# Down projection of the two FFNs: the 64-row tail pair of the first three block products computed with paired half-array matmuls, with matching changes to loads, padding, step order and semaphore counts

A Trainium2 kernel in raw Bass, reviewed for correctness before it was run.

## The reference

~~~python
import math
import jax, jax.numpy as jnp
from jax import lax
import numpy as np
D_MODEL = 1024
BATCH = 1
SEQ = 1024
DEPTH = 1
HEAD_DIM = 64
POOL_WINDOWS = (2, 4, 8, 16)
POOL_GROUP_DIM = D_MODEL // 16
POOL_DIM = len(POOL_WINDOWS) * POOL_GROUP_DIM
ATTN_GROUPS = ((128, 1), (512, 4), (2048, 16))
N_ATTN_HEADS = (D_MODEL - POOL_DIM) // HEAD_DIM
HEADS_PER_GROUP = N_ATTN_HEADS // len(ATTN_GROUPS)
ATTN_DIM = N_ATTN_HEADS * HEAD_DIM
D_MIX = POOL_DIM + ATTN_DIM
D_IN = POOL_DIM + 3 * ATTN_DIM
D_FF = 64 * int(math.ceil(8 * D_MODEL / (3 * 64)))
RMS_EPS = 1e-6
kernel_name = "hymba_pool_dilated_alibi_macaron"
def alibi_slopes():
    s = np.array([2.0 ** (-8.0 * (i + 1) / N_ATTN_HEADS) for i in range(N_ATTN_HEADS)], np.float32)
    return jnp.asarray(s)
def rmsnorm(x, g):
    xf = x.astype(jnp.float32)
    y = xf * lax.rsqrt(jnp.mean(xf * xf, axis=-1, keepdims=True) + RMS_EPS)
    return (y * g.astype(jnp.float32)).astype(x.dtype)
def swiglu(h, w_gate, w_up, w_down):
    return (jax.nn.silu(h @ w_gate) * (h @ w_up)) @ w_down
def pool_mixer(u, w_lin, scale):
    B, S, _ = u.shape
    G = len(POOL_WINDOWS)
    uf = u.astype(jnp.float32).reshape(B, S, G, POOL_GROUP_DIM)
    csum = jnp.concatenate([jnp.zeros((B, 1, G, POOL_GROUP_DIM), jnp.float32),
                            jnp.cumsum(uf, axis=1)], axis=1)
    t = jnp.arange(S)
    outs = []
    for g, w in enumerate(POOL_WINDOWS):
        lo = jnp.clip(t - w // 2, 0, S)
        hi = jnp.clip(t - w // 2 + w, 0, S)
        cg = csum[:, :, g]
        win_sum = jnp.take(cg, hi, axis=1) - jnp.take(cg, lo, axis=1)
        mean = win_sum / (hi - lo).astype(jnp.float32)[None, :, None]
        outs.append(mean - uf[:, :, g])
    y = jnp.stack(outs, axis=2).astype(u.dtype)
    y = jnp.einsum('bsgc,gce->bsge', y, w_lin)
    return y.reshape(B, S, POOL_DIM) * scale
def dilated_window_attention(q, k, v, window, dilation, slopes):
    B, S, H, Dh = q.shape
    n_side = (window // 2) // dilation
    blk = n_side
    L = S // dilation
    nb = -(-L // blk)
    Lp = nb * blk
    def to_sub(a):
        return a.reshape(B, L, dilation, H, Dh).transpose(0, 2, 1, 3, 4).reshape(B * dilation, L, H, Dh)
    def windows(a):
        a = jnp.pad(to_sub(a), ((0, 0), (blk, Lp - L + blk), (0, 0), (0, 0)))
        a = a.reshape(-1, nb + 2, blk, H, Dh)
        return jnp.concatenate([a[:, :-2], a[:, 1:-1], a[:, 2:]], axis=2)
    qs = jnp.pad(to_sub(q), ((0, 0), (0, Lp - L), (0, 0), (0, 0))).reshape(-1, nb, blk, H, Dh)
    kw, vw = windows(k), windows(v)
    rel = jnp.arange(3 * blk)[None, :] - blk - jnp.arange(blk)[:, None]
    key_idx = (jnp.arange(nb)[:, None] - 1) * blk + jnp.arange(3 * blk)[None, :]
    valid = (jnp.abs(rel) <= n_side)[None] & ((key_idx >= 0) & (key_idx < L))[:, None, :]
    dist = (jnp.abs(rel) * dilation).astype(jnp.float32)
    bias = -slopes.astype(jnp.float32)[:, None, None] * dist[None]
    s = jnp.einsum('znqhd,znkhd->znhqk', qs, kw).astype(jnp.float32) * (Dh ** -0.5)
    s = jnp.where(valid[None, :, None], s + bias[None, None], -jnp.inf)
    m = jnp.max(s, axis=-1, keepdims=True)
    p = jnp.exp(s - m)
    den = jnp.sum(p, axis=-1)
    o = jnp.einsum('znhqk,znkhd->znqhd', p, vw.astype(jnp.float32))
    den_t = jnp.swapaxes(den, 2, 3)
    o = o / den_t[..., None]
    lse = jnp.swapaxes(m[..., 0], 2, 3) + jnp.log(den_t)
    def from_sub(a):
        a = a.reshape((B, dilation, Lp) + a.shape[3:])[:, :, :L]
        a = jnp.swapaxes(a, 1, 2)
        return a.reshape((B, S) + a.shape[3:])
    return from_sub(o), from_sub(lse)
def attention_mixer(q, k, v):
    B, S = q.shape[:2]
    slopes = alibi_slopes()
    outs, lses = [], []
    for gi, (window, dilation) in enumerate(ATTN_GROUPS):
        hs = slice(gi * HEADS_PER_GROUP, (gi + 1) * HEADS_PER_GROUP)
        o, lse = dilated_window_attention(q[:, :, hs], k[:, :, hs], v[:, :, hs],
                                          window, dilation, slopes[hs])
        outs.append(o)
        lses.append(lse)
    alpha = jax.nn.softmax(jnp.stack(lses, axis=0), axis=0)
    o = jnp.concatenate([outs[g] * alpha[g][..., None] for g in range(len(ATTN_GROUPS))], axis=2)
    return o.reshape(B, S, ATTN_DIM).astype(q.dtype)
def setup_inputs(seed: int = 0) -> dict:
    key = jax.random.key(seed)
    ks = jax.random.split(key, 20)
    f32 = jnp.float32
    def nrm(k, shape, fan_in):
        return jax.random.normal(k, shape, f32) * (fan_in ** -0.5)
    def gain(k, n):
        return 1.0 + 0.02 * jax.random.normal(k, (DEPTH, n), f32)
    return {
        "x": jax.random.normal(ks[0], (BATCH, SEQ, D_MODEL), f32),
        "g_ffn1_pre": gain(ks[1], D_MODEL),
        "w1_gate": nrm(ks[2], (DEPTH, D_MODEL, D_FF), D_MODEL),
        "w1_up": nrm(ks[3], (DEPTH, D_MODEL, D_FF), D_MODEL),
        "w1_down": nrm(ks[4], (DEPTH, D_FF, D_MODEL), D_FF),
        "g_ffn1_post": gain(ks[5], D_MODEL),
        "g_mix_pre": gain(ks[6], D_MODEL),
        "w_in": nrm(ks[7], (DEPTH, D_MODEL, D_IN), D_MODEL),
        "w_pool_lin": nrm(ks[8], (DEPTH, len(POOL_WINDOWS), POOL_GROUP_DIM, POOL_GROUP_DIM), POOL_GROUP_DIM),
        "pool_scale": gain(ks[9], POOL_DIM),
        "w_out": nrm(ks[10], (DEPTH, D_MIX, D_MODEL), D_MIX),
        "g_mix_post": gain(ks[11], D_MODEL),
        "g_ffn2_pre": gain(ks[12], D_MODEL),
        "w2_gate": nrm(ks[13], (DEPTH, D_MODEL, D_FF), D_MODEL),
        "w2_up": nrm(ks[14], (DEPTH, D_MODEL, D_FF), D_MODEL),
        "w2_down": nrm(ks[15], (DEPTH, D_FF, D_MODEL), D_FF),
        "g_ffn2_post": gain(ks[16], D_MODEL),
    }
def reference(x, g_ffn1_pre, w1_gate, w1_up, w1_down, g_ffn1_post, g_mix_pre, w_in,
              w_pool_lin, pool_scale, w_out, g_mix_post, g_ffn2_pre, w2_gate, w2_up,
              w2_down, g_ffn2_post):
    B, S, _ = x.shape
    for l in range(DEPTH):
        x = x + 0.5 * rmsnorm(swiglu(rmsnorm(x, g_ffn1_pre[l]), w1_gate[l], w1_up[l], w1_down[l]),
                              g_ffn1_post[l])
        h = rmsnorm(x, g_mix_pre[l])
        z = h @ w_in[l]
        u = z[..., :POOL_DIM]
        qkv = z[..., POOL_DIM:].reshape(B, S, 3, N_ATTN_HEADS, HEAD_DIM)
        a_pool = pool_mixer(u, w_pool_lin[l], pool_scale[l])
        a_attn = attention_mixer(qkv[:, :, 0], qkv[:, :, 1], qkv[:, :, 2])
        mix = jnp.concatenate([a_pool.astype(x.dtype), a_attn.astype(x.dtype)], axis=-1) @ w_out[l]
        x = x + rmsnorm(mix, g_mix_post[l])
        x = x + 0.5 * rmsnorm(swiglu(rmsnorm(x, g_ffn2_pre[l]), w2_gate[l], w2_up[l], w2_down[l]),
                              g_ffn2_post[l])
    return x
_drawn_inputs = setup_inputs
def setup_inputs(seed=0):
    import zlib
    import numpy as np
    out = dict(_drawn_inputs(seed))
    spreads = {}
    factors = {'g_ffn1_pre': 3.802,
     'g_ffn1_post': 5.631,
     'g_mix_pre': 3.698,
     'pool_scale': 12.003,
     'g_mix_post': 11.96,
     'g_ffn2_pre': 20.5,
     'g_ffn2_post': 36.563}
    for name, (base, spread) in spreads.items():
        noise = np.random.default_rng([zlib.crc32(name.encode()), seed]).standard_normal(out[name].shape)
        drawn = base * np.exp(spread * noise) if base else spread * noise
        out[name] = __import__('jax').numpy.asarray(drawn.astype(out[name].dtype))
    for name, factor in factors.items():
        out[name] = (out[name] * factor).astype(out[name].dtype)
    return out
~~~

## The kernel before

This version passed the check below.

Parts that the change does not touch are left out, as marked.

~~~python
from contextlib import ExitStack
import numpy as np
import concourse.bass as bass
from concourse import mybir
F32 = mybir.dt.float32
F32R = mybir.dt.float32r
ALU = mybir.AluOpType
ACT = mybir.ActivationFunctionType
AX = mybir.AxisListType
P = 128
SEQ, D = 1024, 1024
HALF = SEQ // 2
HT = HALF // P
NT = SEQ // P
DT = D // P
FF = 64 * -(-8 * D // (3 * 64))
HEAD = 64
NGROUP, HPG = 3, 4
POOL_DIM = D // 4
POOL_WINDOWS = (2, 4, 8, 16)
DILATION = (1, 4, 16)
N_HEADS = NGROUP * HPG
SIDE = 64
RMS_EPS = 1e-6
QK_SCALE = HEAD ** -0.5
MASKED = 1e30
NTILES = NGROUP * NT
PAD = max(POOL_WINDOWS) // 2
SLOPES = [float(np.float32(2.0 ** (-8.0 * (i + 1) / N_HEADS))) for i in range(N_HEADS)]
STAT_EXP = 7
POOL_STEPS = 1 + 2 * (2 + 4) + 4 * len(POOL_WINDOWS)
GP, PAIRS, PROD, HALF_D = 10, 11, 7, DT // 2
UNITS = 2 * GP
TAIL0 = 2 * P * GP
TAIL = FF - TAIL0 - P
X_T, Y_T, Z_T = range(3)
FIRST_G = [(X_T, 0), (Y_T, 0), (Z_T, 0)], [(Z_T, 1), (X_T, 1), (Y_T, 1)]
FIRST_M = [(0, 0), (1, 0), (0, 4), (1, 4), (0, 3), (1, 3), (0, 2), (1, 2), (0, 1), (1, 1), (0, 5), (1, 5), (0, 6), (1, 6)]
M_ORDER = FIRST_M + [(n, k) for n in range(2, UNITS) for k in range(PROD)]
M_STEPS = len(M_ORDER)
G_STEPS, D_STEPS = M_STEPS + 6, PAIRS * PROD
M_FRONT = 4
M_AT = {nk: m + 3 if m < M_FRONT else m + 6 for m, nk in enumerate(M_ORDER)}
TAIL_AT = {(X_T, 0): 0, (Y_T, 0): 1, (Z_T, 0): 2, (Z_T, 1): 7, (X_T, 1): 8, (Y_T, 1): 9}
TAIL_BANK = {(X_T, 0): 7, (Y_T, 0): 6, (Z_T, 0): 7, (Z_T, 1): 1, (X_T, 1): 5, (Y_T, 1): 1}
FIRST_STEPS = M_AT[2, 0]
G_BANK = (0, 1, 2, 3, 0, 1, 3)
OP_A11, OP_A12, OP_S2, OP_S3, OP_S1, OP_A22, OP_S4 = range(7)
OP_A21 = OP_S2
X_OP = (OP_A11, OP_S2, OP_S3, OP_S1, OP_A12, OP_A22, OP_S4)
T_AT = {1: 1, 2: 2, 3: 0, 5: 3}
T_USER = (3, 1, 2, 5)
T_LIST = [(0, 0), (0, 1), (1, 0), (0, 2), (1, 2), (0, 3), (1, 1), (1, 3)]\
    + [(n, t) for n in range(2, UNITS) for t in (0, 2, 1, 3)]
T_NO = {nt: i + 1 for i, nt in enumerate(T_LIST)}
POST_LIST = [(0, 1), (0, 2), (0, 3), (1, 1), (1, 2), (1, 3), (0, 4), (1, 4), (0, 5), (1, 5)]\
    + [(n, e) for n in range(2, UNITS) for e in range(1, 6)]
POST_NO = {ne: i + 1 for i, ne in enumerate(POST_LIST)}
POSTS = len(POST_LIST)
TURN2_AFTER = {0: 0, 1: 1, 3: 2, 4: 3}
TURN1_BANK, TURN2_BANK = (6, 0, 2, 4), (2, 0, 2, 6)
S_LIST = [(o, i) for o in (OP_S3, OP_S1, OP_S2, OP_S4) for i in range(HT)]
S_NO = {x: i + 1 for i, x in enumerate(S_LIST)}
N_S = len(S_LIST)
B11, B12, B21, B22 = range(4)
T_DOWN = [(B22,), (B21, "+", B22), (B21, "-", B11), (B12, "-", B22), (B21,), (B11,), (B12,)]
D_BANK = (4, 0, 0, 4, 0, 4, 0)
ON_TOP = (2, 6)
SUM_AT = [sum(1 for t in T_DOWN[:q] if len(t) == 3) for q in range(PROD + 1)]
D_SUMS = SUM_AT[-1] * PAIRS
AHEAD = {4: 0, 6: 1}
U_SUMS = [(0, "+", 1), (2, "+", 1), (2, "-", 0), (0, "+", 3), (3, "-", 1)]
H_OF = (7, 8, 1, 0, 4, 5, 6)
C11, C12, C21, C22 = range(4)
ACT_EVAC = [((C11, -1.0), (C12, 1.0)), ((C21, -1.0),), (), ((C22, 1.0),), (), (), ()]
DVE_EVAC = [(), (), ((C11, "+"), (C21, "+")), ((C12, "+"),), ((C11, "+"),), ((C21, "+"), (C22, "-")), ((C22, "+"),)]
W_GROUPS = [(0, 1), (1, 2), (2, 5), (5, 8), (8, 11)]
SQ1_AT, Z_AT, NEW_AT, SQ2_AT, NORM_AT = (0, 1, 2, 3), (2, 4, 6, 9), (3, 5, 7, 10), (4, 6, 8, 11), (6, 8, 10, 13)
TURN_AT, TURN_BANK, LO_AT, EVAC_AT = (14, 15, 17, 18), (4, 6, 4, 6), (15, 16, 18, 19), (11, 12, 12, 13)
RING, ST = 6, 6
LAST_PARTS = [(slice(0, D),)] * (HT - 1) + [(slice(0, HALF), slice(HALF, D))]
RAW_SLOTS = 4
IN_UNITS = (POOL_DIM + 3 * N_HEADS * HEAD) // P
OUT_UNITS = DT
OUT_TILES = [(0, 1), (2, 3, 4), (5, 6, 7)]
_sizes = [G_STEPS, D_STEPS, IN_UNITS, IN_UNITS, 3 * OUT_UNITS, G_STEPS, D_STEPS]
_starts = [sum(_sizes[:n]) for n in range(len(_sizes) + 1)]
G0, D0 = [_starts[0], _starts[5]], [_starts[1], _starts[6]]
IN_U0, OUT_U0, STEPS_ALL = [_starts[2], _starts[3]], _starts[4], _starts[-1]
D_SLOT = (1, 2, 0)
LATE = 5
LATE0 = D_STEPS - LATE
LATE_AHEAD = {LATE0 - 3: (LATE0 - 1, LATE0), LATE0 - 2: (LATE0 + 1, LATE0 + 2), LATE0 - 1: (LATE0 + 3,), LATE0: (LATE0 + 4,)}
_groups = [2 + 6 * a + 2 * g + e for g in range(NGROUP) for a in range(3) for e in range(2)]
IN_COLS = [_groups + [0, 1], [0, 1] + _groups]
Q_FFN, Q_MIX = (0, 16), 8
R_FFN, R_MIX = (0, 16), 8
OUT_SQ1, OUT_NEW, OUT_SQ2 = (7, 8, 16, 17, 19), (8, 9, 17, 18, 21), (9, 10, 18, 19, 22)
OUT_NORM, OUT_TURN = (10, 11, 19, 20), (12, 14, 20, 22)
EARLY = len(OUT_SQ1)
FILL, FILL_BANK = (6, 0, 8, 3, 14), (5, 5, 5, 5, 6)
STEPS = NTILES + 3
SCHEDULE = {
# ... lines 104 to 119 left out
AFTER_IN = [("nat", 0), ("v", 8), ("wh", 1), ("step", 19), ("wl", 1), ("v", 9), ("pool", 0), ("step", 20), ("v", 10), ("pool", 1),
            ("step", 21), ("xh", 0), ("v", 11), ("pool", 2), ("step", 22), ("xl", 0), ("pool", 3), ("stat", 19),
            ("step", 23), ("unit", 0), ("stat", 20), ("xh", 1), ("step", 24), ("nat", 1), ("step", 25), ("step", 26)]
SCORES_FIRST = 19
LAST_VALUES = 2
HI_AT, LO_AT_ROW = 0, 32
OUT_EARLY = OUT_UNITS - 1
POOL_LO = (5, 6, 7)
V_NO, POOL_NO = (*range(8), 11, 12, 14, 16), (13, 15, 17, 18)
STAT_NO = {8: (1, 0), 9: (1, 1), 19: (2, 0), 20: (2, 1)}
TR_NAT, TR_ROWS, TR_END = (10, 21), 22, 36
SPREAD_IN = {l: (20 + 2 * l, 21 + 2 * l) for l in range(2, OUT_UNITS)}
TR_BANK = [4 + b for b in range(4)] + [7] * 7 + [5, 7] * 5 + [5] + [7, 4, 5, 6] * 3 + [7, 4]
TR_ON_DVE = (1, 3, 4, 5, 7, 10, 11, 16, 21, *range(22, TR_END))
TR_ON_ACT = [b not in TR_ON_DVE for b in range(TR_END)]
# ... lines 135 to 152 left out
def layer_program(nc, io, out, xs1, xs2):
    hd = nc.dram_tensor("hd_dram", (PROD, PAIRS, P, HALF), F32).ap()
    ctx = ExitStack()
    with ctx:
        def sb(name, shape, dt=F32):
            return ctx.enter_context(nc.sbuf_tensor(name, shape, dt))
        def over(kb, name, shape, dt=F32):
            with ExitStack() as st:
                if kb:
                    st.enter_context(nc.sbuf_tensor("in_front_of_" + name, [P, 256 * kb], F32))
                return st.enter_context(nc.sbuf_tensor(name, shape, dt))
        def sem(name):
            return ctx.enter_context(nc.semaphore(name))
# ... lines 166 to 182 left out
        with ExitStack() as st:
            st.enter_context(nc.sbuf_tensor("in_front_of_wins", [P, 4 * D], F32))
            wins = [st.enter_context(nc.sbuf_tensor(f"win{n}", [P, PAD + SEQ], F32)) for n in (0, 1)]
# ... lines 186 to 221 left out
        with ExitStack() as st:
            st.enter_context(nc.sbuf_tensor("in_front_of_probsT", [P, 136 * 256 + 2 * (PAD + SEQ)], F32))
            probsT = st.enter_context(nc.sbuf_tensor("probsT", [P, 2, 2, HPG * P], F32))
# ... lines 225 to 232 left out
        ps = ctx.enter_context(nc.psum_tensor("ps", [P, 8, 512], F32))
# ... lines 234 to 247 left out
        post = sem("post")
        sil_done = sem("sil_done")
        h_done = sem("h_done")
        u_done = sem("u_done")
        t2_done = sem("t2_done")
        ahead_done = sem("ahead_done")
        y_act = sem("y_act")
        y_dve = sem("y_dve")
        mix_act = sem("mix_act")
        mix_dve = sem("mix_dve")
        mix_fin = sem("mix_fin")
        s3_done = sem("s3_done")
        s14_done = sem("s14_done")
# ... lines 261 to 316 left out
        zeroed = sem("zeroed")
        def wait(eng, s, n):
            if n > 0:
                eng.wait_ge(s, n)
        def unit_slot(n):
            return n % 2
# ... lines 323 to 332 left out
        def big(slot, part):
            return ring[:, slot, part, :]
        def d_ops(p, d):
            if p and d in (LATE0, LATE0 + 1):
                return late_ops[d - LATE0][:, 0, :], late_ops[d - LATE0][:, 1, :]
# ... lines 338 to 353 left out
                    u_b[:, 0, :], u_b[:, 2, :])[x]
        def up_rows(half):
            return up_rows0 if half == 0 else hst[:, 3, :]
        def tail_ready(eng, p, x):
            eng.wait_ge(tail_done, 4 * p + (1, 3, 4, 2)[x])
            if x in (1, 3):
                eng.wait_ge(pad_done, 4 * p + (2 if x == 1 else 1))
        def wd_block(b, j):
            if b == B12:
                return wd12[0][:, j, :] if j < 5 else wd12[1][:, j - 5, :]
            return wd[b][:, j, :]
        def wd_ready(eng, p, b, j):
            g = next(n for n, (a, e) in enumerate(W_GROUPS) if a <= j < e)
            eng.wait_ge(wd_in[b][g], 16 * (p + 1))
            if j == 0 and b in (B21, B22):
                eng.wait_ge(pad_done, 4 * p + (3 if b == B22 else 4))
        def plain_ready(eng, p, q, j):
            if q in AHEAD:
                eng.wait_ge(ahead_done, PAIRS * (2 * p + AHEAD[q]) + j + 1)
            else:
                wd_ready(eng, p, T_DOWN[q][0], j)
        def y_tile(i):
# ... lines 376 to 378 left out
        def xn_tile(p, i):
            return xn_67[:, i - 6, :] if p and i >= 6 else y_tile(i)
        def d_bank(q, i):
            return D_BANK[q] + i
        def evac_count(table, p, q, i, c):
            n = [HT * sum(map(len, table[:a])) for a in range(PROD + 1)]
            return p * n[-1] + n[q] + len(table[q]) * i + c + 1
        def half0_ready(eng, p, i):
            eng.wait_ge(y_act, evac_count(ACT_EVAC, p, 0, i, 1))
            eng.wait_ge(y_dve, evac_count(DVE_EVAC, p, 4, i, 0))
        def half1_ready(eng, p, i):
            eng.wait_ge(y_act, evac_count(ACT_EVAC, p, 3, i, 0))
            eng.wait_ge(y_dve, evac_count(DVE_EVAC, p, 6, i, 0))
        def s_sum(o, i):
            y = y1 if o in (OP_S2, OP_S3) else y0
# ... lines 394 to 402 left out
        def x_turned(bank, b):
            return ps[:, bank + b, :].rearrange("p (a c) -> p a c", a=HALF_D)
        def x_stored(eng, r):
            eng.wait_ge(x_out[r % 2], 16 * (r // 2 + 1))
        def tr_copied(eng, b):
            on_act = TR_ON_ACT[b]
            eng.wait_ge(tr_act if on_act else tr_dve, sum(1 for a in TR_ON_ACT[:b + 1] if a == on_act))
        def copy_v(copy, v):
            b = V_NO[v]
# ... lines 412 to 434 left out
        def _(sp):
            def load_tail(p, t):
                if p:
                    sp.wait_ge(lo_done, G0[1] + t - RAW_SLOTS + 1)
                dst = raw[:, t, :].rearrange("p (a f) -> p a f", a=DT)
                for c, name in enumerate((("gate",), ("up",), ("gate", "up"))[t]):
                    w = io[f"w{p + 1}_{name}"].rearrange("(a p) f -> p a f", p=P)
                    if t == Z_T:
                        sp.dma_start(dst[:, :, c * TAIL:(c + 1) * TAIL], w[:, :, TAIL0 + P:FF]).then_inc(tail_in[t], 16)
                    else:
                        sp.dma_start(dst, w[:, :, TAIL0:TAIL0 + P]).then_inc(tail_in[t], 16)
            def load_unit(p, n):
                if n < 2:
                    sp.wait_ge(lo_done, G0[p] + 2 + n)
                else:
                    sp.wait_ge(lo_done, max(g_step(p, n - 2, k) for k in range(PROD)))
                w, j = io[f"w{p + 1}_" + ("gate", "up")[n % 2]], n // 2
                sp.dma_start(unit_raw(n), w.rearrange("(a p) f -> p a f", p=P)[:, :, 2 * P * j:2 * P * (j + 1)])\
                  .then_inc(u_loaded[unit_slot(n)], 16)
            def store_tail(p):
                for x in sorted(H_OF):
                    if x < 4:
                        tail_ready(sp, p, x)
                    else:
                        sp.wait_ge(u_done, 5 * PAIRS * p + x - 3)
                    sp.dma_start(hd[H_OF.index(x), 0, :, :], tail_operand(x)).then_inc(h_out, 16)
            def store_h(p, j):
                sp.wait_ge(h_out, 16 * PROD * (PAIRS * p + j + 1))
                for x in sorted(H_OF):
                    if x < 4:
                        sp.wait_ge(h_done, 4 * (GP * p + j) + x + 1)
                    else:
                        sp.wait_ge(u_done, 5 * (PAIRS * p + j + 1) + x - 3)
                    sp.dma_start(hd[H_OF.index(x), j + 1, :, :], h_operand(x)).then_inc(h_out, 16)
            def gate_up(p):
                load_unit(p, 0)
                load_unit(p, 1)
                store_tail(p)
                for n in range(2, UNITS):
                    load_unit(p, n)
                    if n >= 4 and n % 2 == 0:
                        store_h(p, n // 2 - 2)
                store_h(p, GP - 2)
            def load_operand(p, d):
                q, j = divmod(d, PAIRS)
                if d >= ST:
                    sp.wait_ge(lo_done, D0[p] + d - ST + 1)
                else:
                    sp.wait_ge(used, G0[p] + G_STEPS - (5 if d < 4 else 4))
                sp.wait_ge(h_out, 16 * PROD * (PAIRS * p + j + 1))
                sp.dma_start(st_op[:, d % ST, 0:HALF], hd[q, j, :, :]).then_inc(st_in[d % ST], 16)
            def load_down(p, b, g):
                j0, j1 = W_GROUPS[g]
                w, cols = io[f"w{p + 1}_down"], slice(b % 2 * HALF, (b % 2 + 1) * HALF)
                if j0 == 0:
                    rows = (P, TAIL)[b // 2]
                    r0 = TAIL0 + b // 2 * P
                    sp.dma_start(wd_block(b, 0)[0:rows, :], w[r0:r0 + rows, cols]).then_inc(wd_in[b][g], 16)
                    return
                dst = wd12[j0 // 5][:, j0 % 5:j0 % 5 + j1 - j0, :] if b == B12 else wd[b][:, j0:j1, :]
                rows = w[2 * P * (j0 - 1):2 * P * (j1 - 1), cols].rearrange("(j h p) c -> h p j c", h=2, p=P)
                sp.dma_start(dst, rows[b // 2]).then_inc(wd_in[b][g], 16)
            def down(p):
                end = G0[p] + G_STEPS
                for d in range(4):
                    load_operand(p, d)
                sp.wait_ge(used, end - 4)
                load_down(p, B22, 0)
                load_down(p, B22, 1)
                load_operand(p, 4)
                load_operand(p, 5)
                sp.wait_ge(used, end - 3)
                for g in (2, 3, 4):
                    load_down(p, B22, g)
                sp.wait_ge(used, end)
                for g in (0, 1):
                    load_down(p, B21, g)
                store_h(p, GP - 1)
                for d in range(ST, D_STEPS):
# ... lines 514 to 520 left out
            def load_proj(u, dst, src):
                k = u - IN_U0[0]
                sp.wait_ge(lo_done, D0[0] if k < RAW_SLOTS else u - RAW_SLOTS + 1)
                sp.dma_start(dst(raw[:, k % RAW_SLOTS, :]), src).then_inc(p_loaded[k % RAW_SLOTS], 16)
            def project():
                for hf in (0, 1):
# ... lines 527 to 532 left out
            def load_x0(i):
                sp.dma_start(y_tile(i), io["x"][i * P:(i + 1) * P, :]).then_inc(x0_in[i], 16)
            for i in range(HT):
                load_x0(i)
# ... lines 537 to 540 left out
            for ap, name in ((edge[:, :, :], "edge"), (pool_scale[:, :], "pool_scale"), (distance[:, :], "distance")):
                sp.dma_start(ap, io[name]).then_inc(const_in, 16)
            gate_up(0)
            down(0)
# ... lines 545 to 549 left out
            for n, (i, c) in enumerate((i, c) for i in range(HT) for c in LAST_PARTS[i]):
                sp.wait_ge(last_dve, n + 1)
                sp.dma_start(out[HALF + i * P:HALF + (i + 1) * P, c], y1[:, i, c]).then_inc(last_out, 16)
            sp.wait_ge(last_out, 16 * (NT + 1))
        @block.scalar
        def _(act):
# ... lines 556 to 560 left out
            def hi_g(p, m):
# ... lines 562 to 564 left out
                elif p:
                    act.wait_ge(used, G0[1])
                if k in T_AT:
                    act.wait_ge(t_done, len(T_LIST) * p + T_NO[n, T_AT[k]])
                    src = t_tile(n, T_AT[k])
                else:
                    act.wait_ge(u_loaded[unit_slot(n)], 16 * (GP * p + n // 2 + 1))
                    src = w_block(n, {0: B11, 4: B21, 6: B22}[k])
                act.activation(small(m % RING, 0), src, ACT.Copy).then_inc(hi_done, 4 if m == M_FRONT - 1 else 1)
            def hi_d(p, d):
                q, j = divmod(d, PAIRS)
                hi = d_ops(p, d)[0]
                if p and d in (LATE0, LATE0 + 1):
                    act.wait_ge(lo_done, D0[p] + PAIRS * (PROD - 1))
                elif p and d > LATE0:
                    act.wait_ge(used, D0[p] + d - LATE + 1)
                else:
                    act.wait_ge(used, G0[p] + G_STEPS - 4 + 2 * d if d < 3 else D0[p] + d - 2)
                act.wait_ge(st_in[d % ST], 16 * sum(1 for p2 in (0, 1) for d2 in range(D_STEPS)
                                                    if (p2, d2) <= (p, d) and d2 % ST == d % ST))
                src = st_op[:, d % ST, :]
                if len(T_DOWN[q]) == 3:
                    act.wait_ge(t2_done, D_SUMS * p + SUM_AT[q] * PAIRS + j + 1)
                    a = act.activation(hi, src, ACT.Copy)
                else:
                    plain_ready(act, p, q, j)
# ... lines 591 to 593 left out
            def hi_proj(u):
                k = u - IN_U0[0]
                act.wait_ge(p_loaded[k % RAW_SLOTS], 16 * (k // RAW_SLOTS + 1))
                if u < OUT_U0 + 2:
                    act.wait_ge(used, D0[0] + D_STEPS - 2 + k if k < 2 else u - 1)
                elif u == OUT_U0 + 2:
                    act.wait_ge(pool_step, POOL_STEPS)
# ... lines 601 to 606 left out
            def x_load(r):
# ... lines 608 to 610 left out
                if r in (0, 1):
                    act.wait_ge(lo_done, D0[0])
                if r in (R_MIX, R_MIX + 1):
                    act.wait_ge(pT_done, NTILES)
                if r in (R_FFN[1], R_FFN[1] + 1):
                    act.wait_ge(lo_done, D0[1])
                if r >= NT:
                    x_stored(act, r - NT)
# ... lines 619 to 649 left out
            def x_hi(q, bank):
# ... lines 651 to 655 left out
                a.then_inc(xhi_done, 1)
            def x_copy(q, bank, late=False):
                if late:
                    act.wait_ge(xlo_done, q + 1)
                act.activation(y0[:, q % NT, :], ps[:, bank:bank + 2, :].rearrange("p a b -> p (a b)"), ACT.Copy)\
                   .then_inc(xcopy_done, 1)
            def s_hi(p, o):
                for i in range(HT):
# ... lines 664 to 667 left out
                    if i == 0 and o != OP_S3:
                        act.wait_ge(used, G0[p] + TAIL_AT[(Z_T, 1) if o == OP_S1 else (Y_T, 1)] + 1)
                    if i == 0 and o == OP_S1:
                        act.wait_ge(tail_done, 4 * p + 2)
# ... lines 672 to 960 left out
            def last_tiles():
                for i in range(HT):
                    act.wait_ge(y_dve, evac_count(DVE_EVAC, 1, PROD - 1, i, 0))
                    act.wait_ge(sq1_done, R_FFN[1] + HT + i)
                    act.activation(junk_d[:, HALF:D], y_at(C22, i), ACT.Square, accum_out=ss1[:, HT + i:HT + i + 1])\
                       .then_inc(sq1_done, 1)
            act.dma_start(g_pre_r[:, :], io["g_ffn1_pre"].to_broadcast([P, D])).then_inc(g0_in, 16)
            act.dma_start(ident[:, :], io["ident"]).then_inc(ident_in, 16)
            for i in range(HT):
                sq2(i, junk_0[:, i, :])
# ... lines 971 to 997 left out
        def _(dve):
            def lo_tail(p, t):
                dve.wait_ge(hi_done, G0[p] + t + 1)
                dve.tensor_tensor(tail_w[t][:, 1, :], raw[:, t, :], tail_w[t][:, 0, :].bitcast(F32), ALU.subtract)\
                   .then_inc(lo_done, 1)
            def lo_g(p, m):
                n, k = M_ORDER[m]
                dve.wait_ge(hi_done, g_step(p, n, k))
                src = t_tile(n, T_AT[k]) if k in T_AT else w_block(n, {0: B11, 4: B21, 6: B22}[k])
                dve.tensor_tensor(small(m % RING, 1), src, small(m % RING, 0).bitcast(F32), ALU.subtract)\
                   .then_inc(lo_done, 4 if m == M_FRONT - 1 else 1)
            def lo_d(p, d):
                q, j = divmod(d, PAIRS)
                dve.wait_ge(hi_done, D0[p] + d + 1)
                src, (hi, lo) = st_op[:, d % ST, :], d_ops(p, d)
                if len(T_DOWN[q]) == 3:
                    a = dve.tensor_tensor(lo, src, hi.bitcast(F32), ALU.subtract)
                else:
                    dve.tensor_tensor(lo[:, 0:HALF], src[:, 0:HALF], hi[:, 0:HALF].bitcast(F32), ALU.subtract)
                    a = dve.tensor_tensor(lo[:, HALF:D], wd_block(T_DOWN[q][0], j), hi[:, HALF:D].bitcast(F32),
                                          ALU.subtract)
                a.then_inc(lo_done, 1)
            def w_lo(u):
                k, b = u - IN_U0[0], out_slot(u)
                return dve.tensor_tensor(big(b, 1), raw[:, k % RAW_SLOTS, :], big(b, 0).bitcast(F32), ALU.subtract)
            def lo_proj(u):
                dve.wait_ge(hi_done, u + 1)
                w_lo(u).then_inc(lo_done, 1)
            def scale_y(r, g_post):
                y = y_tile(r % NT)
# ... lines 1028 to 1037 left out
            def x_norm(q, g_pre):
# ... lines 1039 to 1043 left out
                dve.scalar_tensor_tensor(out=dst, in0=y_tile(i), scalar=r2[:, i:i + 1], in1=g_pre[:, :], op0=ALU.mult,
                                         op1=ALU.mult).then_inc(xn_done, 1)
            def x_lo(q, bank, copied=False):
                dve.wait_ge(xhi_done, q + 1)
                if copied:
# ... lines 1049 to 1053 left out
            def split_first(p, i):
# ... lines 1055 to 1058 left out
                if p and i >= 2:
                    x_stored(dve, R_MIX + HT + i)
                dve.tensor_tensor(s_sum(OP_S3, i), y0[:, i, 0:HALF], ps[:, bank, :], ALU.subtract).then_inc(s3_done, 1)
            def split_rest(p, i):
                q, bank = Q_FFN[p] + HT + i, TURN2_BANK[i]
                x_second_lo(q, bank, 1)
                dve.wait_ge(s3_done, HT * p + i + 1)
                dve.tensor_tensor(s_sum(OP_S2, i), ps[:, bank + 1, :], s_sum(OP_S3, i), ALU.subtract).then_inc(xlo_done, 1)
            def x_second_lo(q, bank, b):
                dve.tensor_tensor(x_split(q, 1)[b], x_turned(bank, b), x_split(q, 0)[b].bitcast(F32), ALU.subtract)
# ... lines 1069 to 1071 left out
            def s_14(p, i):
                dve.wait_ge(xlo_done, Q_FFN[p] + HT + i + 1)
                dve.tensor_tensor(s_sum(OP_S1, i), s_sum(OP_S2, i), s_sum(OP_S1, i), ALU.add).then_inc(s14_done, 1)
                dve.tensor_tensor(s_sum(OP_S4, i), s_sum(OP_S4, i), s_sum(OP_S2, i), ALU.subtract).then_inc(s14_done, 1)
            def s_lo(p, o):
                for i in range(HT):
                    dve.wait_ge(shi_done, N_S * p + S_NO[o, i])
                    cols = slice(i * P, (i + 1) * P)
                    dve.tensor_tensor(xg[:, o, 1, :, cols], s_sum(o, i).rearrange("p (a c) -> p a c", a=HALF_D),
                                      xg[:, o, 0, :, cols].bitcast(F32), ALU.subtract).then_inc(slo_done, 1)
            def combine(p, n, e):
                j = n // 2
# ... lines 1084 to 1171 left out
            def gate_up(p):
                first_steps(p)
                m = len(FIRST_M)
                for n in range(2, UNITS):
                    for k in range(PROD):
# ... lines 1177 to 1199 left out
                        m += 1
                dve.wait_ge(u_done, 5 * PAIRS * (p + 1) - 3)
                for x in (6, 7, 8):
                    if x == 8:
# ... lines 1204 to 1206 left out
                    dve.tensor_tensor(h_operand(x), hst[:, a, :], hst[:, b, :], ALU.add if op == "+" else ALU.subtract)\
                       .then_inc(u_done, 1)
            def evac(p, q, i):
                if DVE_EVAC[q]:
                    if p == 1 and q == PROD - 1 and i < HT - 1:
                        dve.wait_ge(d_fin, 2 * (HT - 1) + i + 1)
                    else:
                        dve.wait_ge(used, D0[p] + PAIRS * (q + 1))
                    if ACT_EVAC[q]:
                        dve.wait_ge(y_act, evac_count(ACT_EVAC, p, q, i, len(ACT_EVAC[q]) - 1))
                for n, (c, sign) in enumerate(DVE_EVAC[q]):
# ... lines 1218 to 1224 left out
                    y, m = y_at(c, i), ps[:, d_bank(q, i), :]
                    dve.tensor_tensor(y, y, m, ALU.add if sign == "+" else ALU.subtract).then_inc(y_dve, 1)
            def t_ahead(p, q, j):
                dst = wd_block(T_DOWN[q][0], j)
                x, y = (B11, B22) if q == 4 else (B11, B12)
                dve.wait_ge(t2_done, D_SUMS * p + SUM_AT[2 if q == 4 else 3] * PAIRS + j + 1)
                wd_ready(dve, p, x, j)
                wd_ready(dve, p, y, j)
                dve.tensor_tensor(dst, wd_block(x, j), wd_block(y, j), ALU.add)\
                   .then_inc(ahead_done, 1)
            def down(p):
                for d in range(D_STEPS):
                    q, j = divmod(d, PAIRS)
                    for later in d_ahead(p, d) if d else ():
                        lo_d(p, later)
# ... lines 1240 to 1511 left out
        def _(pool):
# ... lines 1513 to 1520 left out
            def scale_of_y(r):
                pool.wait_ge(sq1_done, r + 1)
                rstd(ss1, ms1, r1, r % NT, ms1_done, r, not R_MIX <= r < R_FFN[1]).then_inc(r1_done, 1)
            def scale_x(q):
                pool.wait_ge(sq2_done, q + 1)
                rstd(ss2, ms2, r2, q % NT, ms2_done, q, False).then_inc(r2_done, 1)
            def gains(post_to, post_of, pre_to=None, pre_of=None):
                if post_of:
                    pool.dma_start(post_to[:, :], io[post_of].to_broadcast([P, D])).then_inc(g_in, 16)
                if pre_of:
                    pool.dma_start(pre_to[:, :], io[pre_of].to_broadcast([P, D])).then_inc(g_in, 16)
            def t_add(p, n, t):
                if n:
                    pool.wait_ge(lo_done, g_step(p, n - 1, T_USER[t]))
                elif p:
                    pool.wait_ge(xnew_done, R_MIX + 7 + t // 2)
                pool.wait_ge(u_loaded[unit_slot(n)], 16 * (GP * p + n // 2 + 1))
                if t in (1, 3):
                    pool.wait_ge(t_done, len(T_LIST) * p + T_NO[n, 0 if t == 1 else 1])
                if t in (0, 1) and n:
                    pool.wait_ge(t_done, len(T_LIST) * p + T_NO[n - 1, 1 if t == 0 else 3])
                b = [w_block(n, b) for b in range(4)]
                x, y = ((b[B12], b[B11]), (b[B22], t_tile(n, 0)), (b[B22], b[B12]), (t_tile(n, 1), b[B21]))[t]
                pool.tensor_tensor(t_tile(n, t), x, y, ALU.subtract).then_inc(t_done, 1)
            def pad(p, no, ap, last, count):
                pool.wait_ge(last, count)
                pool.memset(ap[TAIL:P, :], 0.0).then_inc(pad_done, 1)
                pool.wait_ge(pad_done, 4 * p + no)
            def tail_sums(p):
                for x, (a, op, b) in enumerate(U_SUMS):
                    tail_ready(pool, p, a)
                    tail_ready(pool, p, b)
                    if x == 0:
                        pool.wait_ge(slo_done, N_S * p + S_NO[OP_S2, HT - 1])
                        pool.wait_ge(s14_done, 2 * HT * (p + 1))
                    pool.tensor_tensor(tail_operand(4 + x), tail_operand(a), tail_operand(b),
                                       ALU.add if op == "+" else ALU.subtract).then_inc(u_done, 1)
            def h_sums(p, j):
                for x, (a, op, b) in enumerate(U_SUMS[:2] if j == GP - 1 else U_SUMS):
                    pool.wait_ge(h_done, 4 * (GP * p + j) + max(a, b) + 1)
                    pool.tensor_tensor(h_operand(4 + x), hst[:, a, :], hst[:, b, :],
                                       ALU.add if op == "+" else ALU.subtract).then_inc(u_done, 1)
            def first_steps(p):
                if p:
# ... lines 1565 to 1577 left out
            def gate_up(p):
                first_steps(p)
                for n in range(2, UNITS):
                    for t in (0, 2, 1, 3):
                        t_add(p, n, t)
                    if n % 2 == 0:
                        h_sums(p, n // 2 - 1)
                pool.wait_ge(used, G0[p] + G_STEPS - 4)
                pad(p, 3, wd_block(B22, 0), t_done, len(T_LIST) * (p + 1))
                h_sums(p, GP - 1)
                pool.wait_ge(used, G0[p] + G_STEPS - 3)
                pad(p, 4, wd_block(B21, 0), u_done, 5 * PAIRS * (p + 1))
            def t_down(p, d):
                q, j = divmod(d, PAIRS)
                if d >= ST:
                    pool.wait_ge(lo_done, D0[p] + d - ST + 1)
                x, op, y = T_DOWN[q]
                wd_ready(pool, p, x, j)
                wd_ready(pool, p, y, j)
                pool.tensor_tensor(st_op[:, d % ST, HALF:D], wd_block(x, j), wd_block(y, j),
                                  ALU.add if op == "+" else ALU.subtract).then_inc(t2_done, 1)
            def down(p):
                pool.wait_ge(h_out, 16 * PROD * PAIRS * (p + 1))
                for d in range(D_STEPS):
                    if d + 4 < D_STEPS and len(T_DOWN[(d + 4) // PAIRS]) == 3:
                        t_down(p, d + 4)
                    if d == 2 * PAIRS and p == 0:
                        gains(g_post_b, "g_ffn1_post", g_pre_b, "g_mix_pre")
                    elif d == 2 * PAIRS:
                        gains(g_post_b, "g_ffn2_post")
                    e = d - 5 * PAIRS
                    if e == 0:
                        pool.wait_ge(g_in, (32, 80)[p])
# ... lines 1611 to 1615 left out
            def pooling():
# ... lines 1617 to 1622 left out
                END = PAD + SEQ
# ... lines 1624 to 1648 left out
            def pool_weights():
# ... lines 1650 to 1652 left out
                for n in range(len(POOL_WINDOWS)):
                    a = (n % 2) * HEAD
                    pool.dma_start(sel_w[a:a + HEAD, n // 2, a:a + HEAD], io["w_pool_lin"][n]).then_inc(w_pool_in, 16)
            for i in range(NT):
                scale_x(i)
# ... lines 1658 to 1678 left out
            for n in POOL_LO:
                u = OUT_U0 + n
                pool.wait_ge(w_hi_done, n + 1)
                pool.tensor_tensor(big(out_slot(u), 1), raw[:, (u - IN_U0[0]) % RAW_SLOTS, :],
                                   big(out_slot(u), 0).bitcast(F32), ALU.subtract).then_inc(pool_lo, 1)
            pool.wait_ge(g_in, 64)
            for tiles in ((0, 1), (2, 3), (4,)):
# ... lines 1686 to 1704 left out
        def _(pe):
# ... lines 1706 to 1783 left out
            def product(p, m):
                n, k = M_ORDER[m]
                bank, slot, o = g_bank(n, k), m % RING, X_OP[k]
                pe.wait_ge(lo_done, g_step(p, n, k))
                if n == 0 and o not in (OP_A11, OP_A12, OP_A22):
                    pe.wait_ge(slo_done, N_S * p + S_NO[o, HT - 1])
# ... lines 1790 to 1835 left out
            def down(p):
                for d in range(D_STEPS):
# ... lines 1838 to 1843 left out
                    if p == 1 and d >= LATE0:
                        if d == LATE0:
                            last_steps()
                        continue
                    pe.wait_ge(lo_done, D0[p] + d + 1)
                    if d == 0:
                        pe.wait_ge(post, POSTS * p + POST_NO[UNITS - 2, 5])
                        pe.wait_ge(sil_done, 4 * (GP * p + GP - 1) + 1)
                    if d == PAIRS:
                        pe.wait_ge(post, POSTS * (p + 1))
                        pe.wait_ge(h_done, 4 * (GP * p + GP - 1) + 1)
                    for i in range(HT):
                        if j == 0 and q >= 2:
                            bank_left(p, q, i)
                        mm = tile_product(p, d, i)
                        if q == 1 and j == PAIRS - 1 and i < HT - 1:
                            mm.then_inc(d_fin, 1)
                    mm.then_inc(used, 1)
            def bank_left(p, q, i):
                b = (None, None, 1, 0, 2, 3, 4)[q]
                if ACT_EVAC[b]:
# ... lines 1865 to 1870 left out
                acc, at = ps[:, d_bank(q, i), :], slice(i * P, (i + 1) * P)
                s_hi, s_lo = hi[:, at], lo[:, at]
                w_hi, w_lo = hi[:, HALF:D], lo[:, HALF:D]
                pe.matmul(acc, s_hi, w_hi, start=(j == 0 and not top), stop=False, skip_group_check=top)
                pe.matmul(acc, s_hi, w_lo, start=False, stop=False, skip_group_check=top)
                return pe.matmul(acc, s_lo, w_hi, start=False, stop=(j == PAIRS - 1), skip_group_check=top)
            def last_steps():
                pe.wait_ge(lo_done, D0[1] + LATE0 + 2)
                for i in (0, 1):
                    tile_product(1, LATE0, i)
                    tile_product(1, LATE0 + 1, i)
                for i in range(HT):
                    for d in range(LATE0 + (2 if i < 2 else 0), D_STEPS):
                        if i == 0:
                            pe.wait_ge(lo_done, D0[1] + d + 1)
                        mm = tile_product(1, d, i)
                        if i == HT - 1:
# ... lines 1888 to 1890 left out
            def weights_by_x(u, half, bank, mid=()):
                pe.wait_ge(lo_done, u + 1)
                hi = big(out_slot(u), 0).rearrange("p (a f) -> p a f", a=DT)
                lo = big(out_slot(u), 1).rearrange("p (a f) -> p a f", a=DT)
# ... lines 1895 to 1902 left out
            def project_in():
                pe.wait_ge(xlo_done, Q_MIX + HT)
                for l in range(IN_UNITS):
                    if l % 4 == 3 and l // 4 < HT:
                        pe.wait_ge(y_dve, evac_count(DVE_EVAC, 0, PROD - 1, 1, 0))
                        turn_x(Q_MIX + HT + l // 4, 0)
                    wait(pe, z_evac, l - 1)
# ... lines 1910 to 1922 left out
            def turn_v(v):
                g, c = divmod(v, 4)
                last = 8 + 6 * g
                pe.wait_ge(z_evac, IN_UNITS + last)
                if v < 2:
                    pe.wait_ge(pT_dve, 1)
# ... lines 1929 to 2134 left out
def kernel(**inputs):
# ... lines 2136 to 2147 left out
    io = {n: nc.dram_tensor(f"in_{n}_dram", a.shape, F32, kind="ExternalInput").ap() for n, a in arrays.items()}
    out = nc.dram_tensor("out_dram", (SEQ, D), F32, kind="ExternalOutput").ap()
    xs1 = nc.dram_tensor("xs1_dram", (SEQ, D), F32).ap()
    xs2 = nc.dram_tensor("xs2_dram", (SEQ, D), F32).ap()
# ... lines 2152 to 2155 left out
~~~

## The change

The last pair of feed-forward blocks has only 64 real rows in its second half, so products 0, 1 and 2 of the Strassen-style down projection have only 64 contributing rows there. The change duplicates those rows into partitions 64 to 127 and lets the two row halves of the array each serve a different token tile, halving the matmul time of those three steps. Product 0 now takes the tail pair last, so its weights can be loaded later. The zero padding of B22, needed from product 3 on, moves into the down phase, and the B21 pad goes away.

~~~diff
--- before.py
+++ after.py
@@ -65,8 +65,10 @@
 B11, B12, B21, B22 = range(4)
 T_DOWN = [(B22,), (B21, "+", B22), (B21, "-", B11), (B12, "-", B22), (B21,), (B11,), (B12,)]
 D_BANK = (4, 0, 0, 4, 0, 4, 0)
 ON_TOP = (2, 6)
+HALF_ROWS = (0, 1, 2)
+FIRST_J = (1,) + (0,) * (PROD - 1)
 SUM_AT = [sum(1 for t in T_DOWN[:q] if len(t) == 3) for q in range(PROD + 1)]
 D_SUMS = SUM_AT[-1] * PAIRS
 AHEAD = {4: 0, 6: 1}
 U_SUMS = [(0, "+", 1), (2, "+", 1), (2, "-", 0), (0, "+", 3), (3, "-", 1)]
@@ -82,8 +84,11 @@
 RAW_SLOTS = 4
 IN_UNITS = (POOL_DIM + 3 * N_HEADS * HEAD) // P
 OUT_UNITS = DT
 OUT_TILES = [(0, 1), (2, 3, 4), (5, 6, 7)]
+def down_step(d):
+    q, j = divmod(d, PAIRS)
+    return q, (j + FIRST_J[q]) % PAIRS
 _sizes = [G_STEPS, D_STEPS, IN_UNITS, IN_UNITS, 3 * OUT_UNITS, G_STEPS, D_STEPS]
 _starts = [sum(_sizes[:n]) for n in range(len(_sizes) + 1)]
 G0, D0 = [_starts[0], _starts[5]], [_starts[1], _starts[6]]
 IN_U0, OUT_U0, STEPS_ALL = [_starts[2], _starts[3]], _starts[4], _starts[-1]
@@ -250,8 +255,9 @@
         h_done = sem("h_done")
         u_done = sem("u_done")
         t2_done = sem("t2_done")
         ahead_done = sem("ahead_done")
+        top_done = sem("top_done")
         y_act = sem("y_act")
         y_dve = sem("y_dve")
         mix_act = sem("mix_act")
         mix_dve = sem("mix_dve")
@@ -356,18 +362,24 @@
             return up_rows0 if half == 0 else hst[:, 3, :]
         def tail_ready(eng, p, x):
             eng.wait_ge(tail_done, 4 * p + (1, 3, 4, 2)[x])
             if x in (1, 3):
-                eng.wait_ge(pad_done, 4 * p + (2 if x == 1 else 1))
+                eng.wait_ge(pad_done, 3 * p + (2 if x == 1 else 1))
         def wd_block(b, j):
             if b == B12:
                 return wd12[0][:, j, :] if j < 5 else wd12[1][:, j - 5, :]
             return wd[b][:, j, :]
         def wd_ready(eng, p, b, j):
             g = next(n for n, (a, e) in enumerate(W_GROUPS) if a <= j < e)
-            eng.wait_ge(wd_in[b][g], 16 * (p + 1))
-            if j == 0 and b in (B21, B22):
-                eng.wait_ge(pad_done, 4 * p + (3 if b == B22 else 4))
+            eng.wait_ge(wd_in[b][g], (32 if j == 0 and b in (B21, B22) else 16) * (p + 1))
+        def wd22_padded(eng, p):
+            eng.wait_ge(pad_done, 3 * p + 3)
+        def half_rows(d):
+            q, j = down_step(d)
+            return j == 0 and q in HALF_ROWS
+        def st_count(p, d):
+            return 16 * sum((1 + half_rows(d2) + (d2 == 2 * PAIRS)) for p2 in (0, 1) for d2 in range(D_STEPS)
+                            if (p2, d2) <= (p, d) and d2 % ST == d % ST)
         def plain_ready(eng, p, q, j):
             if q in AHEAD:
                 eng.wait_ge(ahead_done, PAIRS * (2 * p + AHEAD[q]) + j + 1)
             else:
@@ -475,22 +487,31 @@
                     if n >= 4 and n % 2 == 0:
                         store_h(p, n // 2 - 2)
                 store_h(p, GP - 2)
             def load_operand(p, d):
-                q, j = divmod(d, PAIRS)
+                q, j = down_step(d)
                 if d >= ST:
                     sp.wait_ge(lo_done, D0[p] + d - ST + 1)
                 else:
                     sp.wait_ge(used, G0[p] + G_STEPS - (5 if d < 4 else 4))
                 sp.wait_ge(h_out, 16 * PROD * (PAIRS * p + j + 1))
+                if half_rows(d):
+                    sp.dma_start(st_op[0:TAIL, d % ST, 0:HALF], hd[q, j, 0:TAIL, :]).then_inc(st_in[d % ST], 16)
+                    sp.dma_start(st_op[TAIL:P, d % ST, 0:HALF], hd[q, j, 0:TAIL, :]).then_inc(st_in[d % ST], 16)
+                    if q == 2:
+                        sp.dma_start(st_op[TAIL:P, d % ST, HALF:D], io[f"w{p + 1}_down"][TAIL0:TAIL0 + TAIL, 0:HALF])\
+                          .then_inc(st_in[d % ST], 16)
+                    return
                 sp.dma_start(st_op[:, d % ST, 0:HALF], hd[q, j, :, :]).then_inc(st_in[d % ST], 16)
             def load_down(p, b, g):
                 j0, j1 = W_GROUPS[g]
                 w, cols = io[f"w{p + 1}_down"], slice(b % 2 * HALF, (b % 2 + 1) * HALF)
                 if j0 == 0:
                     rows = (P, TAIL)[b // 2]
                     r0 = TAIL0 + b // 2 * P
                     sp.dma_start(wd_block(b, 0)[0:rows, :], w[r0:r0 + rows, cols]).then_inc(wd_in[b][g], 16)
+                    if rows == TAIL:
+                        sp.dma_start(wd_block(b, 0)[TAIL:P, :], w[r0:r0 + rows, cols]).then_inc(wd_in[b][g], 16)
                     return
                 dst = wd12[j0 // 5][:, j0 % 5:j0 % 5 + j1 - j0, :] if b == B12 else wd[b][:, j0:j1, :]
                 rows = w[2 * P * (j0 - 1):2 * P * (j1 - 1), cols].rearrange("(j h p) c -> h p j c", h=2, p=P)
                 sp.dma_start(dst, rows[b // 2]).then_inc(wd_in[b][g], 16)
@@ -498,14 +519,13 @@
                 end = G0[p] + G_STEPS
                 for d in range(4):
                     load_operand(p, d)
                 sp.wait_ge(used, end - 4)
-                load_down(p, B22, 0)
                 load_down(p, B22, 1)
                 load_operand(p, 4)
                 load_operand(p, 5)
                 sp.wait_ge(used, end - 3)
-                for g in (2, 3, 4):
+                for g in (2, 3, 4, 0):
                     load_down(p, B22, g)
                 sp.wait_ge(used, end)
                 for g in (0, 1):
                     load_down(p, B21, g)
@@ -571,18 +591,17 @@
                     act.wait_ge(u_loaded[unit_slot(n)], 16 * (GP * p + n // 2 + 1))
                     src = w_block(n, {0: B11, 4: B21, 6: B22}[k])
                 act.activation(small(m % RING, 0), src, ACT.Copy).then_inc(hi_done, 4 if m == M_FRONT - 1 else 1)
             def hi_d(p, d):
-                q, j = divmod(d, PAIRS)
+                q, j = down_step(d)
                 hi = d_ops(p, d)[0]
                 if p and d in (LATE0, LATE0 + 1):
                     act.wait_ge(lo_done, D0[p] + PAIRS * (PROD - 1))
                 elif p and d > LATE0:
                     act.wait_ge(used, D0[p] + d - LATE + 1)
                 else:
                     act.wait_ge(used, G0[p] + G_STEPS - 4 + 2 * d if d < 3 else D0[p] + d - 2)
-                act.wait_ge(st_in[d % ST], 16 * sum(1 for p2 in (0, 1) for d2 in range(D_STEPS)
-                                                    if (p2, d2) <= (p, d) and d2 % ST == d % ST))
+                act.wait_ge(st_in[d % ST], st_count(p, d))
                 src = st_op[:, d % ST, :]
                 if len(T_DOWN[q]) == 3:
                     act.wait_ge(t2_done, D_SUMS * p + SUM_AT[q] * PAIRS + j + 1)
                     a = act.activation(hi, src, ACT.Copy)
@@ -1006,9 +1025,9 @@
                 src = t_tile(n, T_AT[k]) if k in T_AT else w_block(n, {0: B11, 4: B21, 6: B22}[k])
                 dve.tensor_tensor(small(m % RING, 1), src, small(m % RING, 0).bitcast(F32), ALU.subtract)\
                    .then_inc(lo_done, 4 if m == M_FRONT - 1 else 1)
             def lo_d(p, d):
-                q, j = divmod(d, PAIRS)
+                q, j = down_step(d)
                 dve.wait_ge(hi_done, D0[p] + d + 1)
                 src, (hi, lo) = st_op[:, d % ST, :], d_ops(p, d)
                 if len(T_DOWN[q]) == 3:
                     a = dve.tensor_tensor(lo, src, hi.bitcast(F32), ALU.subtract)
@@ -1229,8 +1248,10 @@
                 x, y = (B11, B22) if q == 4 else (B11, B12)
                 dve.wait_ge(t2_done, D_SUMS * p + SUM_AT[2 if q == 4 else 3] * PAIRS + j + 1)
                 wd_ready(dve, p, x, j)
                 wd_ready(dve, p, y, j)
+                if q == 4 and j == 0:
+                    wd22_padded(dve, p)
                 dve.tensor_tensor(dst, wd_block(x, j), wd_block(y, j), ALU.add)\
                    .then_inc(ahead_done, 1)
             def down(p):
                 for d in range(D_STEPS):
@@ -1544,9 +1565,9 @@
                 pool.tensor_tensor(t_tile(n, t), x, y, ALU.subtract).then_inc(t_done, 1)
             def pad(p, no, ap, last, count):
                 pool.wait_ge(last, count)
                 pool.memset(ap[TAIL:P, :], 0.0).then_inc(pad_done, 1)
-                pool.wait_ge(pad_done, 4 * p + no)
+                pool.wait_ge(pad_done, 3 * p + no)
             def tail_sums(p):
                 for x, (a, op, b) in enumerate(U_SUMS):
                     tail_ready(pool, p, a)
                     tail_ready(pool, p, b)
@@ -1581,27 +1602,39 @@
                     for t in (0, 2, 1, 3):
                         t_add(p, n, t)
                     if n % 2 == 0:
                         h_sums(p, n // 2 - 1)
-                pool.wait_ge(used, G0[p] + G_STEPS - 4)
-                pad(p, 3, wd_block(B22, 0), t_done, len(T_LIST) * (p + 1))
                 h_sums(p, GP - 1)
-                pool.wait_ge(used, G0[p] + G_STEPS - 3)
-                pad(p, 4, wd_block(B21, 0), u_done, 5 * PAIRS * (p + 1))
             def t_down(p, d):
                 q, j = divmod(d, PAIRS)
                 if d >= ST:
                     pool.wait_ge(lo_done, D0[p] + d - ST + 1)
                 x, op, y = T_DOWN[q]
                 wd_ready(pool, p, x, j)
                 wd_ready(pool, p, y, j)
+                if half_rows(d) and q == 2:
+                    pool.wait_ge(st_in[d % ST], st_count(p, d))
+                    top, low = slice(0, TAIL), slice(TAIL, P)
+                    pool.tensor_tensor(st_op[top, d % ST, HALF:D], wd_block(x, j)[top, :], wd_block(y, j)[top, :],
+                                       ALU.subtract).then_inc(top_done, 1)
+                    pool.wait_ge(t2_done, D_SUMS * p + PAIRS)
+                    pool.wait_ge(top_done, p + 1)
+                    pool.tensor_tensor(st_op[low, d % ST, HALF:D], wd_block(x, j)[low, :], st_op[low, d % ST, HALF:D],
+                                       ALU.subtract).then_inc(t2_done, 1)
+                    pool.wait_ge(t2_done, D_SUMS * p + PAIRS + 1)
+                    return
+                if j == 0 and q == 3:
+                    wd22_padded(pool, p)
                 pool.tensor_tensor(st_op[:, d % ST, HALF:D], wd_block(x, j), wd_block(y, j),
                                   ALU.add if op == "+" else ALU.subtract).then_inc(t2_done, 1)
             def down(p):
                 pool.wait_ge(h_out, 16 * PROD * PAIRS * (p + 1))
                 for d in range(D_STEPS):
                     if d + 4 < D_STEPS and len(T_DOWN[(d + 4) // PAIRS]) == 3:
                         t_down(p, d + 4)
+                    if d == PAIRS:
+                        pool.wait_ge(lo_done, D0[p] + PAIRS)
+                        pad(p, 3, wd_block(B22, 0), t2_done, D_SUMS * p + 1)
                     if d == 2 * PAIRS and p == 0:
                         gains(g_post_b, "g_ffn1_post", g_pre_b, "g_mix_pre")
                     elif d == 2 * PAIRS:
                         gains(g_post_b, "g_ffn2_post")
@@ -1851,8 +1884,16 @@
                         pe.wait_ge(sil_done, 4 * (GP * p + GP - 1) + 1)
                     if d == PAIRS:
                         pe.wait_ge(post, POSTS * (p + 1))
                         pe.wait_ge(h_done, 4 * (GP * p + GP - 1) + 1)
+                    if half_rows(d):
+                        for i in (0, 2):
+                            if q >= 2:
+                                bank_left(p, q, i)
+                                bank_left(p, q, i + 1)
+                            mm = half_row_products(p, d, i)
+                        mm.then_inc(used, 1)
+                        continue
                     for i in range(HT):
                         if j == 0 and q >= 2:
                             bank_left(p, q, i)
                         mm = tile_product(p, d, i)
@@ -1873,8 +1914,17 @@
                 w_hi, w_lo = hi[:, HALF:D], lo[:, HALF:D]
                 pe.matmul(acc, s_hi, w_hi, start=(j == 0 and not top), stop=False, skip_group_check=top)
                 pe.matmul(acc, s_hi, w_lo, start=False, stop=False, skip_group_check=top)
                 return pe.matmul(acc, s_lo, w_hi, start=False, stop=(j == PAIRS - 1), skip_group_check=top)
+            def half_row_products(p, d, i):
+                q = d // PAIRS
+                (hi, lo), top = d_ops(p, d), q in ON_TOP
+                j = d % PAIRS
+                for s, w, first, last in ((hi, hi, j == 0, False), (hi, lo, False, False), (lo, hi, False, j == PAIRS - 1)):
+                    for e, r in enumerate((slice(0, TAIL), slice(TAIL, P))):
+                        mm = pe.matmul(ps[:, d_bank(q, i + e), :], s[r, (i + e) * P:(i + e + 1) * P], w[r, HALF:D],
+                                       start=first and not top, stop=last, skip_group_check=top)
+                return mm
             def last_steps():
                 pe.wait_ge(lo_done, D0[1] + LATE0 + 2)
                 for i in (0, 1):
                     tile_product(1, LATE0, i)
~~~

## The check

The check is the build for the chip, then a run in the instruction-level simulator with its race detector on. The run must end, and the outputs must be finite and agree with the reference within bounds. The ways it can end:

A. it passes
B. a data race: two accesses to the same memory (SBUF, PSUM or DRAM) that nothing orders, a PSUM bank conflict among them
C. a semaphore race: a wait that different increments can meet, or an increment or clear that is not ordered with a wait and can change what the wait sees
D. deadlock or hang: instructions wait on each other for ever, whether the build finds the cycle, the simulator stops, or the run times out
E. NaN or inf turns up in an output or on the way
F. wrong values: finite, but they differ from the reference by more than the check allows
G. a read of memory that was never written or still holds another tile's data, or an access out of bounds
H. the build refuses the kernel: no space, an operand or instruction that the hardware rules do not allow, or a check of the builder such as low-precision accumulation
I. the chip stops the program with an error

## The review, before the run

`FF` is 2752, so `TAIL0` is 2560 and `TAIL` is 64. `half_rows(d)` holds at d = 10 (q 0, pair 0 through `FIRST_J`), d = 11 and d = 22.

**Algebra.** Product 0 is (A11+A12)·B22, product 1 is (A12−A22)(B21+B22), product 2 is A22(B21−B11). In each, one factor was zero in rows 64–127, so dropping those rows is exact. Products 3 and 4 need B22 zero below row 64, and `wd22_padded` guards both. Products 5 and 6 do not use B22 or the original B21.

**Duplicated operands.**
- The h rows come from `hd[q, j, 0:TAIL, :]` twice.
- B21 and B22 block 0 are loaded twice.
- For q = 2 the low half must hold B21 − B11[0:64]. The extra DMA takes `[TAIL0:TAIL0 + TAIL, 0:HALF]`, which is B11's top, and the in-place subtract finishes it. All operands start at partition 64.
- Nothing is read unwritten.

**`st_in` counts.** Two DMAs at d = 10 and 11, three at d = 22. `st_count` adds `1 + half_rows(d2) + (d2 == 2 * PAIRS)`, which agrees. Slot 4 receives 16, 32, 16, 48 at d = 4, 10, 16, 22. Each reload waits for `lo_done` of the previous user, so increments do not mix.

**`wd_in`.** Only B21 and B22 group 0 post 32 per phase, and `wd_ready` asks for 32·(p+1) exactly there.

**`pad_done`.** Now three per phase. `tail_ready`, `pad` and `wd22_padded` all use 3·p. No other use is visible, though parts are not shown.

**`t2_done`.** Still 33 per phase, because the top half at d = 22 posts `top_done`. Pool waits on `top_done` before the low half posts `t2_done`. Therefore `t_ahead(4, 0)`, which overwrites B21 block 0 at 33p+12, follows both reads.

**Pad against readers of B22 block 0.** The readers before the memset are `hi_d(10)`, `lo_d(10)` and `t_down(11)`. Pool waits `lo_done` ≥ D0+11, which covers the first two, and `t2_done` ≥ 33p+1, which covers the third.

**Deadlock.** The pad sits at Pool's d = 11, after `t_down(15)`. `lo_d(10)` needs no Pool sum, so that wait resolves. `t_down(22)` now waits for a DMA that needs `lo_done` ≥ D0+17, a value Pool already waited for. `load_operand(9)` now needs pair 10. `store_h(p, GP - 1)` precedes the loop on SP, and DVE finishes the last h sums before its down loop.

**Removed waits.** B22 block 0 is loaded later than before. The low rows of B21 and B22 are written under `used` waits at least as strong as those which already made the top rows of the same columns safe. Pool's dropped waits are covered by its wait for all of `h_out` at the start of `down`.

**PSUM.** `half_row_products` uses the position `d % PAIRS` for start and stop, so product 0 opens at d = 0 (pair 1) and closes at d = 10. Each row half writes its own bank: even tiles from the top, odd from the bottom. The Trainium skill's PSUM page says a start flag clears only its own bank, and that row tiles must not write one bank at the same time. Both conditions hold. For q = 2, `bank_left` is called for i and i+1 before the pair. The `used` increment on the last matmul still gives one per step, and the `continue` skips nothing else.

**Build.** Matmuls with 64 rows starting at 0 and 64 have matching bases, and these are legal row-tile positions by the skill's TensorE page. Float32r operands come from the same tiles as before.

**Numerics.** The same hi/lo terms are summed, in another order.

Least trust: the d = 22 branch of `t_down`, with two half-partition Pool ops, a DMA into the same slot and in-place use. Its waits close each hazard. Next come the unseen lines that might still count pads by four.

A 82%, B 6%, C 3%, D 3%, E 0.5%, F 2%, G 1%, H 2%, I 0.5%.

Forecast: A.

## The result

The version failed with a data race.

~~~text
RaceCondition: Serialization hazard (Pool instruction with Q7 core 4 writing SBUF partitions 64-79 then Pool instruction with Q7 core 0 writing SBUF partitions 64-79): the earlier instruction is Pool instruction #161 and engine Pool is only synchronized with Pool instructions through #157 when the current instruction issues; two Q7 cores both reading, or both writing, the same 16 SBUF partitions at the same time can corrupt data and hang the Pool engine (seen on trn2 hardware). Make the Pool engine wait for the earlier instruction's completion before it issues the current one.
Earlier instruction:
I-7818 :  PL TensorTensor wait:S[wd3_in2]>=16 out=[dt.float32@st_op_set+3584:[[6144, 128], [1, 512]]] in=[dt.float32@wd21_set+2048:[[5632, 128], [1, 512]], dt.float32@wd22_set+2048:[[5632, 128], [1, 512]]] op=AluOpType.add  update:S[t2_done]++1
Current instruction:
I-7821 :  PL Memset wait:S[t2_done]>=1 out=[dt.float32@wd22_set+360448:[[5632, 64], [1, 512]]] mode=Const constant=0  update:S[pad_done]++1
~~~

## The repair

A later version passed the same check. Against the failing version:

~~~diff
--- before.py
+++ after.py
@@ -1627,19 +1627,19 @@
                 pool.tensor_tensor(st_op[:, d % ST, HALF:D], wd_block(x, j), wd_block(y, j),
                                   ALU.add if op == "+" else ALU.subtract).then_inc(t2_done, 1)
             def down(p):
                 pool.wait_ge(h_out, 16 * PROD * PAIRS * (p + 1))
                 for d in range(D_STEPS):
                     if d + 4 < D_STEPS and len(T_DOWN[(d + 4) // PAIRS]) == 3:
                         t_down(p, d + 4)
                     if d == PAIRS:
                         pool.wait_ge(lo_done, D0[p] + PAIRS)
-                        pad(p, 3, wd_block(B22, 0), t2_done, D_SUMS * p + 1)
+                        pad(p, 3, wd_block(B22, 0), t2_done, D_SUMS * p + 5)
                     if d == 2 * PAIRS and p == 0:
                         gains(g_post_b, "g_ffn1_post", g_pre_b, "g_mix_pre")
                     elif d == 2 * PAIRS:
                         gains(g_post_b, "g_ffn2_post")
                     e = d - 5 * PAIRS
                     if e == 0:
                         pool.wait_ge(g_in, (32, 80)[p])
                     for i in range(HT):
                         if e == SQ1_AT[i] + 1:
~~~

## Why

**The fault.** It lies in one argument of the new call in Pool's `down`:

`pad(p, 3, wd_block(B22, 0), t2_done, D_SUMS * p + 1)`

`pad` waits for `last` to reach `count`, then issues `pool.memset(ap[TAIL:P, :], 0.0)` on partitions 64 to 127. The count of one covers only the first Pool sum of the phase.

**Counting the trips.** `PAIRS` is 11, and Pool runs `t_down(p, d + 4)` at the top of trip d when product `(d + 4) // PAIRS` is a sum. The first such trip is d = 7. Trips 7, 8, 9, 10 and 11 issue `t_down` for steps 11, 12, 13, 14 and 15. The pad stands later in trip 11, so five sums precede it. Each posts one `t2_done`, and a wait for 1 leaves the last four possibly unfinished.

**The message.** Offsets are in elements. The earlier instruction reads `wd21_set+2048` and `wd22_set+2048`. With 512 elements a block, that is j = 4. Its output `st_op_set+3584` is 3·1024 + 512, the right half of slot 3. Step 15 has j = 4 and 15 % 6 = 3, so this is `t_down` of step 15, the instruction just before the pad. Its wait `wd3_in2` is the B22 group holding blocks 2 to 4.

The current instruction starts at `wd22_set+360448`, which is 64·5632: row 64 of block 0. It waits for `t2_done` ≥ 1, so this is p = 0. Five sums in a row ending at #161 put step 11 at #157, the point through which the tool says Pool is synchronized.

The two instructions write different bytes. What they share is a partition range. The tool has core 4 write partitions 64–79 in the 128-partition sum and core 0 write them in the memset. The core thus follows an instruction's start partition in the checker's account. A change of start from 0 to 64 moves the work to other cores, and nothing held the memset back until the sum had finished.

The other wait before the pad, `pool.wait_ge(lo_done, D0[p] + PAIRS)`, shows that DVE finished step 10. It says nothing about Pool's sums for steps 12 to 15.

**Why the earlier version was clean.** The two pads at the end of its `gate_up` named the last Pool work. The first waited for every `t_done`, directly after the last `t_add`. The second waited for every `u_done`, after the last `h_sums`. The change kept the helper but passed a count that serves only the byte hazard, namely the read of B22 block 0 by step 11.

**The repair.** The count becomes `D_SUMS * p + 5`. Only Pool's five sums have posted by then in the phase, so 5 means that all of them are complete, step 15 included. This is a real order between the two instructions and not a way around the checker. It cannot block for ever, since all five are issued before the pad. The other lines of the repair diff are context.

The half-row matmuls, the duplicated loads, the rotated order of product 0 and the new DMA counts play no part. They are unchanged in the version that passed.

**Not settled.** The report shows p = 0 only. The same count stands for p = 1, but no report shows it failing there. The run also does not show whether any word would have come out wrong.

## On a chip

It may fail there: the tool's message says that two Q7 cores writing the same 16 partitions at once can corrupt data and hang the Pool engine, "seen on trn2 hardware". The Trainium skill's GPSIMD Engine Reference supports the missing order, since consecutive Pool instructions are no barrier between cores, but it describes stale reads and gives each core fixed partitions. The rest stands on the message alone, and no run on a chip is shown, so whether the two instructions would overlap in time there is open.

## The review in hindsight

The review missed the fault, with 6% on B. The step that fell short is "Pool waits `lo_done` ≥ D0+11, which covers the first two, and `t2_done` ≥ 33p+1, which covers the third." That is true, but it closes the pad only against readers of the same bytes. The review did not ask whether Pool instructions on different bytes need an order among themselves.

The review had the needed count in hand: "The pad sits at Pool's d = 11, after `t_down(15)`." Five sums before a wait for one can leave four in flight, while the memset starts at partition 64 and the sums at 0.

The code hinted that this matters. In the d = 22 branch, the op on partitions 64–127 first waits for `t2_done` at `D_SUMS * p + PAIRS`, all eleven earlier sums, and for `top_done`. Of the sums for steps 12 to 21, step 16 alone writes bytes which that op touches, those of slot 4, and the `lo_done` wait at the top of `t_down` already covers it, so byte hazards do not explain the wait. The removed pads also waited for the full count. The review placed least trust in the d = 22 branch, found its waits sufficient, and did not hold the pad to the same standard.

## What to carry to other kernels

When such an instruction is moved, count again how many Pool instructions now stand in front of it and compare that number with the wait. A wait chosen for a data hazard may be too small for the order between Q7 cores.
